# A change to a kernel

A Trainium2 kernel in Tile. Each change is traced through the code before it is run; then its result is given, and at the end why.

## The inputs

From the reference program:

~~~python
D_MODEL = 1024
BATCH = 1
SEQ = 1024
DEPTH = 1
DEC_BATCH = 8
DEC_SEQ = 8
PAST_LEN = 8192
PAGE_SIZE = 128
D_MIX = D_MODEL
RWKV_DIM = D_MIX // 2
RWKV_HEAD = 64
RWKV_HEADS = RWKV_DIM // RWKV_HEAD
LRU_DIM = D_MIX // 4
LRU_BLOCKS = 4
LRU_BLOCK = LRU_DIM // LRU_BLOCKS
CONV_W = 4
LRU_C = 8.0
S5_DIM = D_MIX - RWKV_DIM - LRU_DIM
S5_GROUP = 16
S5_GROUPS = S5_DIM // S5_GROUP
S5_STATE = 64
D_IN = 3 * RWKV_DIM + 2 * LRU_DIM + S5_DIM
LORA_DECAY = 64
LORA_A = 64
LORA_MV = 32
LORA_GATE = 160
N_MEM = 256
MEM_HEADS = 4
MEM_HEAD_DIM = D_MODEL // MEM_HEADS
D_FF = -(-8 * D_MODEL // (3 * 256)) * 256
RMS_EPS = 1e-6
GN_EPS = 64e-5
kernel_name = 'hybrid_rwkv7_rglru_s5_decoder'
~~~

The reference program's inputs, by name, type and shape:

~~~text
x_prompt: float32 [1, 1024, 1024]
x_sample: float32 [8, 8, 1024]
mem_prompt: float32 [1, 256, 1024]
state_shift: float32 [1, 8, 1024]
state_wkv: float32 [1, 8, 8, 64, 64]
state_conv: float32 [1, 8, 3, 256]
state_lru: float32 [1, 8, 256]
state_s5_re: float32 [1, 8, 16, 64]
state_s5_im: float32 [1, 8, 16, 64]
cache_mem_k: float32 [1, 8, 256, 4, 256]
cache_mem_v: float32 [1, 8, 256, 4, 256]
norm_mix: float32 [1, 1024]
w_in: float32 [1, 1024, 2304]
w_out: float32 [1, 1024, 1024]
mu_rkv: float32 [1, 1536]
mu_wag: float32 [1, 3, 1024]
mu_v: float32 [0, 1024]
w0: float32 [1, 512]
w1: float32 [1, 1024, 64]
w2: float32 [1, 64, 512]
a0: float32 [1, 512]
a1: float32 [1, 1024, 64]
a2: float32 [1, 64, 512]
v0: float32 [0, 512]
v1: float32 [0, 1024, 32]
v2: float32 [0, 32, 512]
g1: float32 [1, 1024, 160]
g2: float32 [1, 160, 512]
k_k: float32 [1, 512]
k_a: float32 [1, 512]
r_k: float32 [1, 8, 64]
ln_x_w: float32 [1, 512]
ln_x_b: float32 [1, 512]
conv_w: float32 [1, 4, 256]
conv_b: float32 [1, 256]
lru_wa: float32 [1, 4, 64, 64]
lru_ba: float32 [1, 256]
lru_wi: float32 [1, 4, 64, 64]
lru_bi: float32 [1, 256]
lru_lambda: float32 [1, 256]
s5_a_re: float32 [1, 16, 64]
s5_a_im: float32 [1, 16, 64]
s5_log_dt: float32 [1, 16]
s5_b_re: float32 [1, 16, 64, 16]
s5_b_im: float32 [1, 16, 64, 16]
s5_c_re: float32 [1, 16, 16, 64]
s5_c_im: float32 [1, 16, 16, 64]
s5_d: float32 [1, 256]
s5_w_glu: float32 [1, 256, 512]
s5_b_glu: float32 [1, 512]
norm_mem_q: float32 [1, 1024]
norm_mem_kv: float32 [1, 1024]
mem_wq: float32 [1, 1024, 1024]
mem_wk: float32 [1, 1024, 1024]
mem_wv: float32 [1, 1024, 1024]
mem_wo: float32 [1, 1024, 1024]
norm_ffn: float32 [1, 1024]
ffn_w_up: float32 [1, 1024, 5632]
ffn_w_down: float32 [1, 2816, 1024]
norm_final: float32 [1024]
~~~

## The kernel

This version passes the check below. Parts that the changes do not touch are left out, as marked.

~~~python
import math
from contextlib import ExitStack, contextmanager
import concourse.bass as bass
import concourse.tile as tile
from concourse import mybir
F32 = mybir.dt.float32
F32R = mybir.dt.float32r
AF = mybir.ActivationFunctionType
OP = mybir.AluOpType
AX = mybir.AxisListType
NOSYNC = mybir.DependencyInfo(mybir.DependencyClass.NoSync, mybir.DependencyReason.DATA)
P = 128
T = 1088
W = (576, 512)
OFF = (0, 576)
GX = ([(0, 288), (288, 288)], [(0, 512)])
GH = ([(0, 288), (288, 296)], [(0, 256), (256, 256)])
NFF = 22
DECAY = math.exp(-0.5)
CW = 137
VEC = {}
def _vec_layout():
    names = [('norm_mix', 8), ('norm_mem_q', 8), ('norm_mem_kv', 8), ('norm_ffn', 8), ('norm_final', 8),
             ('mu_rkv', 12), ('mu_wag', 24), ('w0', 4), ('a0', 4), ('k_k', 4), ('k_a', 4), ('r_k', 4),
             ('ln_x_w', 4), ('ln_x_b', 4), ('conv_w', 8), ('conv_b', 2), ('lru_ba', 2), ('lru_bi', 2),
             ('lru_lambda', 2), ('s5_b_glu', 4), ('state_lru', 16), ('state_conv', 48)]
    o = 0
    for n, w in names:
        VEC[n] = (o, w)
        o += w
    return o
NV = _vec_layout()
CST = {}
def _cst_layout():
    o = 0
    for n, w in [('ident', 128), ('ones', 128), ('blk', 128), ('mask', 128), ('maskS', 128), ('rmask', 8),
                 ('ident64', 64), ('ident16', 16), ('scan', 576)]:
        CST[n] = (o, w)
        o += w
    return o
NC_ = _cst_layout()
def body(tc, I, O, dbg=None):
    nc = tc.nc
    V, S, G, TE = nc.vector, nc.scalar, nc.gpsimd, nc.tensor
    es = ExitStack()
    DRAM = bass.MemoryType.DRAM
    PSUM = bass.MemoryType.PSUM
    R, L_ = "right", "left"
    def pool(name, stack, side=None, space=None, bufs=1):
        kw = dict(name=name, bufs=bufs)
        if space is not None:
            kw['space'] = space
        if space != DRAM:
            kw['reuse_waits'] = "tile"
        if side is not None:
            kw['side'] = side
        return stack.enter_context(tc.tile_pool(**kw))
    def act(out, in_, f=AF.Copy, **kw):
        return S.activation(out, in_, f, **kw)
    def stt(out, a, s, b, o0, o1):
        return V.scalar_tensor_tensor(out, a, s, b, op0=o0, op1=o1)
    def tt(out, a, b, op, eng=None):
        return (eng or V).tensor_tensor(out, a, b, op=op)
    def ts(out, a, s1, s2=None, o0=OP.mult, o1=None, eng=None):
        if s2 is None:
            return (eng or V).tensor_scalar(out, a, s1, None, op0=o0)
        return (eng or V).tensor_scalar(out, a, s1, s2, op0=o0, op1=o1)
    def f32(ap):
        return ap.bitcast(F32)
    def bc(ap, shape):
        return ap.to_broadcast(shape)
    def sview(ap):
        return ap.rearrange("p (b t) -> p b t", t=9)[:, :, 1:9]
    def bview(ap):
        return ap.rearrange("p (b t) -> p b t", t=8)
# ... lines 76 to 78 left out
    wp = pool("wp", es, bufs=2)
    CT = []
    def load_c(pl, first, last):
        lo, hi = CST[first][0], sum(CST[last])
        t = pl.tile([P, hi - lo], F32, name="C_" + first)
        ld(t, I['cst'][:, lo:hi])
        CT.append((t, lo, hi))
    def c_(n, a=0, b=None):
        o, w = CST[n]
        for t, lo, hi in CT:
            if lo <= o < hi:
                return t[:, o - lo + a:o - lo + (w if b is None else b)]
    def v_(n, i=None, k=1):
        o, w = VEC[n]
        if i is None:
            return vec[:, o:o + w]
        return vec[:, o + i:o + i + k]
    load_c(cst, 'ident', 'ones')
    vec = cst.tile([P, NV], F32, name="vec")
    ld(vec, I['vec'])
    ident, ones = c_('ident'), c_('ones')
    kc = cst.tile([P, 8], F32, name="kc")
# ... lines 101 to 103 left out
    def load_w(ap, shape=(P, 8, P)):
        raw = wp.tile(list(shape), F32, name="wr", tag="wr")
        ld(raw, ap)
        return wsplit(raw, list(shape))
    def wsplit(raw, shape):
        hi = wp.tile(shape, F32R, name="wh", tag="wh")
        lo = wp.tile(shape, F32R, name="wl", tag="wl")
        act(hi, raw)
        tt(lo, raw, f32(hi), OP.subtract, G)
        return hi, lo
    pace = [[], 0, 1]
    def paced(mi):
        if pace[0]:
            if pace[1] == 0:
                tc.add_manual_dep(mi.ins, pace[0].pop(0).ins.name, NOSYNC, reason="pace")
                pace[1] = pace[2]
            pace[1] -= 1
    @contextmanager
    def behind(marks, head, step):
        pace[:] = [list(marks), head, step]
        yield
        pace[:] = [[], 0, 1]
    def mm3(out, w, x, n, first=True, last=True, **kw):
        for k in range(n):
            (wh, wl), (xh, xl) = w(k), x(k)
            paced(TE.matmul(out, wh, xh, start=first and k == 0, stop=False, **kw))
            paced(TE.matmul(out, wh, xl, start=False, stop=False, **kw))
            paced(TE.matmul(out, wl, xh, start=False, stop=last and k == n - 1, **kw))
    def rsq(out, in_, scale, eps):
        act(out, in_, AF.Ln, scale=scale, bias=eps)
        act(out, out, AF.Exp, scale=-0.5)
    def split(hi, lo, src):
        act(hi, src)
        tt(lo, src, f32(hi), OP.subtract)
    yr = [[dram.tile([P, 2, W[hf]], F32, name=f"yr{hf}{gr}") for gr in range(2)] for hf in range(2)]
    yb = [[dram.tile([P, W[hf]], F32, name=f"yb{hf}{m}") for m in range(2)] for hf in range(2)]
    yc_d = [[dram.tile([P, W[hf]], F32, name=f"yc{hf}{m}") for m in range(2)] for hf in range(2)]
    kscr = dram.tile([8, P, 256], F32, name="kscr")
    vscr = dram.tile([2, P, 1024], F32, name="vscr")
    wag_d = [[[dram.tile([P, W[hf]], F32, name=f"wag{hf}{kd}{p}") for p in range(4)] for kd in range(2)] for hf in range(2)]
    g_d = [dram.tile([P, 4, W[hf]], F32, name=f"g{hf}") for hf in range(2)]
    NCH = (9, 8)
    ar_d = [dram.tile([P, 4, NCH[hf], 2, 64], F32, name=f"ar{hf}") for hf in range(2)]
    bk_d = [dram.tile([P, 4, NCH[hf], 2, 64], F32, name=f"bk{hf}") for hf in range(2)]
    v_d = [dram.tile([P, 4, W[hf]], F32, name=f"v{hf}") for hf in range(2)]
    bv_d = [dram.tile([P, 4, W[hf]], F32, name=f"bv{hf}") for hf in range(2)]
# ... lines 150 to 153 left out
    H, RS = [], []
    for hf, hp in ((0, hpA), (1, hpB)):
        w = W[hf] + (8 if hf == 0 else 0) + 1
        H.append((hp.tile([P, 8, w], F32R, name="HH"), hp.tile([P, 8, w], F32R, name="HL")))
        RS.append(hp.tile([P, w], F32, name="RS"))
# ... lines 159 to 164 left out
    def bst():
        return psB.tile([P, 512], F32, name="bs", tag="bs", bufs=1)
    def mmt():
        return psD.tile([P, 512], F32, name="mm", tag="mm", bufs=2)
    def smt():
        return psS.tile([P, 512], F32, name="s5", tag="s5", bufs=5)
    HA, LA = H[0]
    HB, LB = H[1]
    NG = (GH[0], [(0, 256), (256, 256)])
    for t in H[0]:
        act(t[:, :, 0:1], bc(k_zero[:, :, None], [P, 8, 1]))
    def load_x(hf, gi):
# ... lines 177 to 180 left out
        for k in range(0, 8, 4):
            x = mp.tile([P, 4, 296], F32, name="x", bufs=4)[:, :, :n]
# ... lines 183 to 195 left out
    drv = mc.tile([P, 64], F32, name="drv")
# ... lines 197 to 219 left out
    pcs = [mc.tile([P, 4, 16], F32, name="pcs0"), mc.tile([P, 4, 8], F32, name="pcs1")]
    pa = mc.tile([P, 2, 8, 8], F32, name="pa")
    pas = mc.tile([P, 2, 8, 8], F32, name="pas")
    zlast = mc.tile([P, 12], F32, name="zlast")
    xlast = mc.tile([P, 2, 3], F32, name="xlast")
    hlast = mc.tile([P, 2], F32, name="hlast")
    def hx(hf, c0, n, s=0):
        HH, HL = H[hf]
        c = slice(1 + c0 - s, 1 + c0 - s + n)
        return lambda k: (HH[:, k, c], HL[:, k, c])
    def win(hf, w, evac):
        wh, wl = w
        for c0, n in GH[hf]:
            pt = mmt()
            mm3(pt[:, :n], lambda k: (wh[:, k, :], wl[:, k, :]), hx(hf, c0, n), 8)
            evac(c0, n, min(n, 512 - c0), pt[:, :n], RS[hf][:, 1 + c0:1 + c0 + n])
    zw, za, zl, zgh, zgl, zq = (lp.tile([P, T], F32R, name=n) for n in ("zw", "za", "zl", "zgh", "zgl", "zq"))
    lo64, hi64 = slice(0, 64), slice(64, 128)
    act(zq[96:128], bc(k_zero[96:128], [32, T]))
    LW = []
    for i, (a, b, mus) in enumerate(((0, 128, (0, 1)), (128, 256, (2,)), (256, 288, (2,)))):
        w = b - a
        raw = wp.tile([P, 8, P], F32, name="wr", tag="wr")
        ld(raw[:, :, :w], I['lora1'][:, :, a:b])
        lmu = lp.tile([P, 8, P], F32, name="lmu", bufs=2) if i < 2 else raw[:, :, 32:64]
# ... lines 245 to 248 left out
        if i < 2:
            LW.append((raw, lmu))
        else:
            LW.append((raw,))
        if i == 0:
            load_x(0, 0)
    def split_w(i, k):
        src, w = LW[i][k], (64 if i == 2 else P)
        pl, tg = (lp, ("lh", "ll")) if (i, k) == (1, 0) else (wp, ("wh", "wl"))
        hi = pl.tile([P, 8, P], F32R, name="wh", tag=tg[0])
        lo = pl.tile([P, 8, P], F32R, name="wl", tag=tg[1])
        act(hi[:, :, :w], src[:, :, :w])
        tt(lo[:, :, :w], src[:, :, :w], f32(hi[:, :, :w]), OP.subtract, V if (i, k) == (0, 0) else G)
        return hi, lo
    def combine(i, w, hf, c0, n, p0, p1):
        r1 = slice(32, 64) if i == 2 else slice(0, w)
        t, u = (lp.tile([P, 512], F32, name=nm, bufs=nb) for nm, nb in (("lt", 2), ("lu", 1)))
# ... lines 266 to 270 left out
        if n > m:
            views.append((bview(u[:, m:m + 64]), sview(t[:, m:n])))
        for d, s in views:
            if i == 0:
# ... lines 275 to 294 left out
    def low_rank(i, ws, hf, gs):
        pts = [[smt() for _ in gs] for _ in range(2)]
        for s, (wh, wl) in enumerate(ws):
            for pt, (c0, n) in zip(pts[s], gs):
                mm3(pt[:, :n], lambda k: (wh[:, k, :], wl[:, k, :]), hx(hf, c0, n, s), 8)
        for p0, p1, (c0, n) in zip(*pts, gs):
            combine(i, P, hf, c0, n, p0[:, :n], p1[:, :n])
# ... lines 302 to 316 left out
    for hf in range(2):
        low_rank(1, ws1, hf, GH[hf])
    wh, wl = split_w(2, 0)
    for hf in range(2):
        for c0, n in NG[hf]:
            pt = smt()
            s = 2 if c0 else 1
            mm3(pt[:64, :n + 2], lambda k: (wh[:, k, :64], wl[:, k, :64]), hx(hf, c0, n + 2, s), 8)
            combine(2, 32, hf, c0, n, pt[:32, s:n + s], pt[32:64, s - 1:n + s - 1])
    sho = lp.tile([P, 8, 9], F32, name="sho")
# ... lines 327 to 334 left out
    p5 = sp.tile([P, 536], F32, name="p5")
    ld(p5, I['s5p'])
    are, aim, ldt = p5[:, 0:8], p5[:, 8:16], p5[:, 16:24]
    Bre, Bim, Cre, Cim = (p5[:, 24 + 128 * i:152 + 128 * i].rearrange("p (g q) -> p g q", g=8) for i in range(4))
    q5 = sp.tile([P, 96], F32, name="q5")
# ... lines 340 to 352 left out
    def cmul(ore, oim, xr, xi, yr, yi, t, neg=False):
        tt(ore, xr, yr, OP.mult)
        tt(t, xi, yi, OP.mult)
        tt(ore, ore, t, OP.subtract)
        tt(oim, xr, yi, OP.mult)
        tt(t, xi, yr, OP.mult)
        if neg:
            stt(oim, oim, -1.0, t, OP.mult, OP.subtract)
        else:
            tt(oim, oim, t, OP.add)
    pw = sp.tile([P, 2, 9, 8], F32, name="pw")
    tsm = sp.tile([P, 1152], F32, name="tsm")
    def powers(t, i1):
        for d in (1, 2, 4):
            lo, hi = i1, i1 + d
            n = [P, d, 8]
            cmul(t[:, 0, hi:hi + d], t[:, 1, hi:hi + d], t[:, 0, lo:lo + d], t[:, 1, lo:lo + d],
                 bc(t[:, 0, hi - 1:hi], n), bc(t[:, 1, hi - 1:hi], n),
                 tsm[:, :8 * d].rearrange("p (a b) -> p a b", b=8))
# ... lines 372 to 393 left out
    bb = sp.tile([P, 2, 8, 16], F32, name="bb")
# ... lines 395 to 397 left out
    def pwb(ri, n0, n1):
        return bc(pw[:, ri, n0:n1, :].rearrange("p t g -> p g t")[:, :, :, None], [P, 8, n1 - n0, 16])
    wt5 = sp.tile([P, 8, 2, 8, 16], F32, name="wt5", tag="wt5")
# ... lines 401 to 404 left out
    cq = sk.tile([P, 2, 8, 9, 16], F32, name="cq", tag="cq")
# ... lines 406 to 409 left out
    wend = sk.tile([P, 8, 2, P], F32, name="wend", tag="wend")
# ... lines 411 to 416 left out
    ks = sp.tile([16, 16, P], F32, name="ks", tag="wt5")
    dd = sp.tile([16, 16], F32, name="dd")
# ... lines 419 to 434 left out
    ks_d = dram.tile([16, 16, P], F32, name="ks_d")
    ld(ks_d, ks)
    s5c.close()
    l3 = wp.tile([32, 512], F32, name="l3", tag="wr")
    ld(l3, I['lora3'])
    l3s = lp.tile([P, 512], F32R, name="l3s")
# ... lines 441 to 444 left out
    raw = wp.tile([P, 1024], F32, name="wr", tag="wr")
    ld(raw, I['lora2'])
    l2h = lp.tile([P, 1024], F32R, name="l2h")
    l2g, l2w, l2a = (lp.tile([P, 512], F32R, name=n) for n in ("l2g", "l2w", "l2a"))
# ... lines 449 to 453 left out
    for hf in range(2):
        for p in range(4):
            for kind in range(3):
                t = lp.tile([P, W[hf]], F32, name="wag", tag=("lmu", "wag")[(p + kind) % 2], bufs=2)
                for c0, n in GX[hf]:
# ... lines 459 to 466 left out
                    else:
                        m2 = slice(512 + P * p, 512 + P * p + P)
                        mm3(pt[:, :n], lambda k: (l2h[:, m2], l2g[:, m]), lambda k: (zgh[:, cols], zgl[:, cols]), 1, last=False)
                        TE.matmul(pt[:, :n], l3s[:, m], zq[:, cols], start=False, stop=True)
                        V.tensor_copy(t[:, c0:c0 + n], pt[:, :n])
                ld(wag_d[hf][kind][p] if kind < 2 else g_d[hf][:, p, :], t)
    u_d = dram.tile([2, P, 8, CW], F32, name="u_d")
    for m in range(2):
        w = load_w(I['w_in'][16 + m])
        uv = lp.tile([P, 8 * CW], F32, name="us", tag=("lh", "ll")[m]).rearrange("p (s c) -> p s c", s=8)
        G.memset(uv[:, :, 128:129], 0.0)
        for hf in range(2):
            def evac_u(c0, n, k, pt, rs):
                c = c0 // 8 + 64 * hf
                tt(uv[:, :, c:c + k // 8].rearrange("p s c -> p c s"), bview(pt[:, :k]), bview(rs[:, :k]), OP.mult)
                if n > k:
                    tt(uv[:, :, 129:137].rearrange("p s c -> p c s"), sview(pt[:, k:]), sview(rs[:, k:]), OP.mult)
# ... lines 484 to 487 left out
    EB = {'zb': 2, 'z': 2, 'k': 2, 't': 5}
    def e(name, tag="t"):
        return ep.tile([P, 592 if tag == 'zb' else 576], F32, name=name, tag=tag, bufs=EB[tag])
    sp = pool("s5", s5, R)
    toe = sp.tile([P, 16, P], F32, name="toe", tag="toe")
    G.memset(toe, 0.0)
    U = sp.tile([P, 16, CW], F32, name="U", tag="U")
# ... lines 495 to 498 left out
    XX = sp.tile([P, 2, 8, CW], F32, name="XX", tag="x")
    G.memset(XX[:, :, :, 0:1], 0.0)
    ld(XX[:, :, :, 129:137], I['s5x0'])
    wsm = sp.tile([P, 2, 8, 8], F32, name="wsm")
    tsm = sp.tile([P, 512], F32, name="tsm", tag="th", bufs=2)
# ... lines 504 to 513 left out
    XB = XX[:, :, :, 1:129].rearrange("p r g (k j) -> p r g k j", j=8)
    def cmac(dre, dim, xr, xi, yr, yi, t):
        for d, a, b, op in ((dre, xr, yr, OP.add), (dre, xi, yi, OP.subtract), (dim, xr, yi, OP.add), (dim, xi, yr, OP.add)):
            tt(t, a, b, OP.mult)
            tt(d, d, t, op)
    def swap(ap):
        st = ap.ap[1][0]
        return bass.AP(tensor=ap.tensor, offset=ap[:, 1:2].offset, ap=[ap.ap[0], [-st, 2]] + list(ap.ap[2:]))
    def cmac2(d, x, j, t):
        shape = list(d.shape)
        ex = (lambda ap: ap[:, :, :, None]) if len(shape) == 4 else (lambda ap: ap)
        yr, yi = bc(ex(pa[:, 0:1, j]), shape), bc(ex(pas[:, :, j]), shape)
        tt(t, x, yr, OP.mult)
        tt(d, d, t, OP.add)
        tt(t, swap(x), yi, OP.mult)
        tt(d, d, t, OP.add)
# ... lines 530 to 536 left out
    for g in (slice(0, 4), slice(4, 8)):
        tv = sp.tile([P, 512], F32, name="tsm", tag="th", bufs=2)[:, :420].rearrange("p (g k j) -> p g k j", k=15, j=7)
# ... lines 539 to 541 left out
    s5o = sp.tile([P, 2, 8, 9], F32, name="s5o")
# ... lines 543 to 546 left out
    ys = sp.tile([P, 16, CW], F32, name="ys", tag="y")
# ... lines 548 to 561 left out
    y_d = dram.tile([P, 16, CW], F32, name="y_d")
    ld(y_d, ys)
    gw = sk.tile([P, 2, 512], F32, name="gw", tag="wend")
    ld(gw, I['w_glu'])
    gwh = sp.tile([P, 2, 512], F32R, name="gwh", tag="toe")
    gwl = sk.tile([P, 2, 512], F32R, name="gwl", tag="cq")
    act(gwh, gw)
    tt(gwl, gw, f32(gwh), OP.subtract, G)
    yc = sp.tile([P, 2, 8, CW], F32, name="yc", tag="x")
    gh = sp.tile([P, 2, T], F32R, name="gh", tag="U")
    gl = sp.tile([P, 2, T], F32R, name="gl", tag="y")
# ... lines 573 to 578 left out
    for hf in range(2):
        for m in range(2):
            yo = sp.tile([P, W[hf]], F32, name="yo", tag="yo", bufs=2)
            for c0, n in GX[hf]:
                c = slice(OFF[hf] + c0, OFF[hf] + c0 + n)
                pts = []
                for half in (1, 0):
                    pt = smt()
                    o = 256 * half + P * m
                    mm3(pt[:, :n], lambda k: (gwh[:, k, o:o + P], gwl[:, k, o:o + P]),
                        lambda k: (gh[:, k, c], gl[:, k, c]), 2)
                    pts.append(pt)
                th = sp.tile([P, 512], F32, name="th", bufs=2)
                act(th[:, :n], pts[0][:, :n], AF.Tanh, scale=0.5, bias=bgh[:, 2 + m:3 + m])
# ... lines 593 to 597 left out
    OWN = (slice(0, 64), slice(64, 128))
# ... lines 599 to 605 left out
        def ev(c0, n, m, pt, rs):
            tt(zb[:, 1 + c0:1 + c0 + n], pt, rs, OP.mult)
# ... lines 608 to 617 left out
    def blocksum(hf, src, use):
        for c0, n in GX[hf]:
            pt = bst()
            TE.matmul(pt[:, :n], blk, src[:, c0:c0 + n], start=True, stop=True)
            use(slice(c0, c0 + n), pt[:, :n])
    inv_d = [dram.tile([4, 4, 8, 32, 32], F32, name=f"inv_d{hf}") for hf in range(2)]
    inv_e = [dram.tile([4, 4, 8, 32, 32], F32, name=f"inv_e{hf}") for hf in range(2)]
    sd_d = dram.tile([4, P, 8], F32, name="sd_d")
    sd_e = dram.tile([4, P, 8], F32, name="sd_e")
    off_d = [dram.tile([2, 32, 4, 8, 32], F32, name=f"off_d{hf}") for hf in range(2)]
    def rwkv_operands(hf, gr):
        w = W[hf]
        wide = ep.tile([P, 2, 576], F32, name="nr2", bufs=1)
        nr2 = wide[:, :, :w]
        ks_ = []
        for i in range(2):
            p = 2 * gr + i
            k = zmix(hf, 4 + p, "k")
            ks_.append(k)
            rn = e("rn")[:, :w]
            act(rn, k, AF.Square, scale=v_('k_k', p))
            blocksum(hf, rn, lambda c, pt: ts(nr2[:, i, c], pt, 1e-24, o0=OP.max))
        act(nr2, nr2, AF.Ln, scale=2.0 ** 30)
        act(nr2, nr2, AF.Exp, scale=-0.5, bias=k_ln30)
        for i in range(2):
# ... lines 643 to 652 left out
            L = Pt = f
# ... lines 654 to 659 left out
            if hf == 0:
                V.tensor_copy(pcs[0][:, p, 8:16], Pt[:, 519:576:8])
            cv = lambda ap: ap.rearrange("p (c t) -> p c t", t=64)
            stt(ta, ta, 0.5, Pi, OP.mult, OP.mult)
            tt(Pi, k, Pi, OP.mult)
# ... lines 665 to 676 left out
            xa = ep.tile([P, 8, 64], F32, name="xa", bufs=2)
# ... lines 678 to 682 left out
            if hf == 0:
# ... lines 684 to 687 left out
                xs = ep.tile([P, 64], F32, name="xs", bufs=1)
                tt(xs, pt[:, :64], c_('maskS', 0, 64), OP.mult)
                xd = ep.tile([P, 8], F32, name="xd", bufs=1)
# ... lines 691 to 697 left out
            ld(v_d[hf][:, p, :], v)
            blocksum(hf, r, lambda c, pt: tt(r[:, c], pt, v[:, c], OP.mult))
            ld(bv_d[hf][:, p, :], r)
    lruw = mc.tile([P, 2, 2, P], F32, name="lruw")
    ld(lruw, I['lru_w'])
    def lru(hf, m):
        w = W[hf]
        ext = e("ext", "zb")
        exs = ep.tile([P, 8, 11], F32, name="exs", bufs=1)
# ... lines 707 to 711 left out
        def evac_x(c0, n, k, pt, rs):
            tt(ext[:, 3 + c0:3 + c0 + k], pt[:, :k], rs[:, :k], OP.mult)
            if n > k:
                tt(exs[:, :, 3:11], sview(pt[:, k:]), sview(rs[:, k:]), OP.mult)
# ... lines 716 to 731 left out
        xc = xc[:, :w]
        tha, thi, a, t2, mu = (e(n)[:, :w] for n in ("tha", "thi", "a", "t2", "mult"))
        for c0, n in GX[hf]:
            for k, (t, b) in enumerate(((tha, bah), (thi, bih))):
# ... lines 736 to 739 left out
        act(a, tha, AF.Exp, scale=ns, bias=ns)
        act(t2, tha, AF.Tanh, scale=s, bias=s)
        tt(mu, a, a, OP.mult)
        stt(mu, mu, 1.0, t2, OP.add, OP.mult)
        act(mu, mu, AF.Sqrt, bias=k_tiny)
        if not hf:
# ... lines 746 to 748 left out
        t8 = ep.tile([P, 8], F32, name="t8", bufs=1)
# ... lines 750 to 761 left out
        else:
            V.tensor_copy(hlast[:, m:m + 1], hs[:, 511:512])
            ho = ep.tile([P, 8], F32, name="ho", bufs=1)
# ... lines 765 to 767 left out
        def evac_g(c0, n, k, pt, rs):
            tt(gz[:, c0:c0 + k], pt[:, :k], rs[:, :k], OP.mult)
            if n > k:
                tt(bview(gz[:, 512:576]), sview(pt[:, k:]), sview(rs[:, k:]), OP.mult)
# ... lines 772 to 788 left out
    def pct(n="pp"):
        return pc.tile([P, 512], F32, name=n, tag="pp", bufs=PPB)
    def unit_inverse(Xt, Wt, nu, nb):
        Xv = Xt[:nu, :nb * nb].rearrange("p (s t) -> p s t", t=nb)
        Wv = Wt[:nu, :nb * nb].rearrange("p (s t) -> p s t", t=nb)
        G.memset(Wt[:nu, :nb * nb], 0.0)
        G.memset(Wt[:nu, 0:nb * nb:nb + 1], 1.0)
        tm = ip.tile([P, 256], F32, name="tm")
        for j in range(nb - 1, 0, -1):
            n = [nu, j, nb - j]
            tv = tm[:nu, :j * (nb - j)].rearrange("p (s t) -> p s t", s=j)
            tt(tv, bc(Xv[:, 0:j, j:j + 1], n), bc(Wv[:, j:j + 1, j:nb], n), OP.mult)
            tt(Wv[:, 0:j, j:nb], Wv[:, 0:j, j:nb], tv, OP.add)
    def inverse(hf):
        Xu, Wu = (ip.tile([P, 1024], F32, name=n, tag=n) for n in ("Xu", "Wu"))
# ... lines 804 to 806 left out
        WT = iw.tile([P, 4, 8, 64], F32, name="WT", bufs=WTBUF)
        TZ, XO = (ip.tile([P, 4, 8, 32], F32, name=n, tag=t) for n, t in (("TZ", "Xu"), ("XO", "Wu")))
# ... lines 809 to 833 left out
    def sample_inverse():
        Xu, Wu = ip.tile([64, 64], F32, name="Xs"), ip.tile([64, 64], F32, name="Ws")
        ld(Xu, sd_d.rearrange("i (u s) t -> (i u) (s t)", s=8))
        unit_inverse(Xu, Wu, 64, 8)
        ld(sd_e.rearrange("i (u s) t -> (i u) (s t)", s=8), Wu)
        wd = ip.tile([P, 4, 8], F32, name="wd")
        ld(wd, sd_e.rearrange("i p t -> p i t"))
        WT = iw.tile([P, 4, 64], F32, name="WTS")
        for i in range(4):
            tt(WT[:, i].rearrange("p (b t) -> p b t", t=8), bc(wd[:, i, None, :], [P, 8, 8]),
               bc(c_('rmask')[:, :, None], [P, 8, 8]), OP.mult)
        return WT
    state = [None, None]
    RING = 4
    PPB, CHB, WTBUF = 2, 3, 1
    chs_es = ExitStack()
    class Chunks:
        def __init__(self, hf, side):
            self.hf = hf
            self.es = ExitStack()
            self.marks, self.ds = [], []
            if hf == 0:
                Chunks.p = pool("chunks", chs_es, side)
            else:
                self.es = chs_es
        def t(self, shape, name, bufs=1):
            return self.p.tile(shape, F32, name=name, bufs=bufs)
        def prep(self, c0, n):
# ... lines 862 to 872 left out
            for gr in range(2):
                g2 = slice(2 * gr, 2 * gr + 2)
                AR, BK, vt = ARs[:, g2], BKs[:, g2], vts[:, g2]
                XT = t([P, 2, n, 64], "XT", RING)
                SV = t([P, 2, 2, n, 64], "SV", RING)
# ... lines 878 to 881 left out
                for i in range(2):
                    for j in range(n):
                        for h in range(2):
# ... lines 885 to 887 left out
                            if before:
                                tc.add_manual_dep(mi.ins, before.ins.name, NOSYNC, reason="in turn")
# ... lines 890 to 913 left out
                for h in range(2):
                    x = OWN[1 - h]
                    for j in range(n):
                        act(SV[x, :, h, j, :], pv[64 * j:64 * j + 64, :, 64 * h:64 * h + 64])
                out.append(dict(AR=AR, XT=XT, SV=SV, BKt=BKt))
            return out
        def start(self, ds):
            self.carry = [None, None]
            for gr in range(2):
                SV = ds[gr]['SV']
# ... lines 924 to 934 left out
        def chain(self, u, ds, nx, WT):
# ... lines 936 to 938 left out
            for j in range(2):
# ... lines 940 to 942 left out
                def mark(mi):
                    self.marks.append(mi)
                for gr in range(2):
                    AR, SV = ds[gr]['AR'], ds[gr]['SV']
                    ch = self.ctile()
                    chs.append(ch)
                    for i in range(2):
                        for h in range(2):
# ... lines 951 to 954 left out
                    V.tensor_copy(u0, ch[:, 0])
                    u0s.append(u0)
                for gr in range(2):
                    ch, u0, SV, AR = chs[gr], u0s[gr], ds[gr]['SV'], ds[gr]['AR']
# ... lines 959 to 969 left out
                for gr in range(2):
# ... lines 971 to 986 left out
                    else:
                        so = mc.tile([P, 2, 64], F32, name="S", bufs=4)
# ... lines 989 to 1001 left out
        def ctile(self):
            return pc.tile([P, 4, 2, 64], F32, name="ch", tag="ch", bufs=CHB)
        def ytile(self):
            return self.t([P, 2, 2, 256], "Y")
# ... lines 1006 to 1035 left out
        def sample_chain(self, ds, WT):
# ... lines 1037 to 1039 left out
            CH = []
            for gr in range(2):
                AR, SV = ds[gr]['AR'], ds[gr]['SV']
# ... lines 1043 to 1045 left out
                ch = self.ctile()
                CH.append(ch)
                for i in range(2):
                    for h in range(2):
# ... lines 1050 to 1097 left out
        def begin(self):
            self.ds = [self.prep(2 * u, 2) for u in range(2)]
        def run(self, WT):
            if not self.ds:
                self.begin()
            ds = self.ds
            self.start(ds[0])
            for u in range(4):
                self.chain(u, ds[u], ds[u + 1] if u < 3 else None, WT)
                if u < 2:
                    ds.append(self.prep(2 * u + 4, 2))
        def run_sample(self, WS):
            self.sample_chain(self.prep(8, 1), WS)
    X, A_, XP = [None, None], [None, None], [None, None]
    x_d = [dram.tile([P, 8, W[hf]], F32, name=f"x{hf}") for hf in range(2)]
    post = ExitStack()
    def open_post(hf):
        xp = pool(f"x{hf}", post, R)
        XP[hf] = xp
        X[hf] = xp.tile([P, 8, W[hf]], F32, name="X")
        A_[hf] = pool(f"acts{hf}", post, R)
        for k in range(0, 8, 2):
            ld(X[hf][:, k:k + 2], I['xr'][:, k:k + 2, OFF[hf]:OFF[hf] + W[hf]])
    def ax(hf, name):
        return A_[hf].tile([P, W[hf]], F32R, name=name, tag="a", bufs=16)
    def split_a(hf, src, name):
        hi, lo = ax(hf, name + "h"), ax(hf, name + "l")
        split(hi, lo, src)
        return hi, lo
    def load_a(hf, src, name):
        t = twp.tile([P, 576], F32, name="raw", tag="raw", bufs=RAW)[:, :W[hf]]
        ld(t, src)
        return split_a(hf, t, name)
    def tmp(name):
        return twp.tile([P, 576], F32, name=name, tag="t", bufs=2)
    def acc_tile(i):
        return (twp, twl)[i % 2].tile([P, 576], F32, name="acc", tag="acc")
    class Norm:
        def __init__(self, hf):
            self.hf = hf
            self.pieces = GX[hf]
            self.acc = acc_tile(hf)
        def add(self, kt, c0, n):
            src, acc = X[self.hf][:, kt, c0:c0 + n], self.acc[:, c0:c0 + n]
            if kt == 0:
                act(acc, src, AF.Square)
            else:
                sq = tmp("sq")
                act(sq[:, :n], src, AF.Square)
                tt(acc, acc, sq[:, :n], OP.add)
        def factor(self):
            for c0, n in self.pieces:
                pt = mm_[0]()
                a = self.acc[:, c0:c0 + n]
                TE.matmul(pt[:, :n], ones, a, start=True, stop=True)
                act(a, pt[:, :n], AF.Ln, scale=1.0 / 1024.0, bias=k_rms)
            lo, hi = self.pieces[0][0], sum(self.pieces[-1])
            rs = self.acc[:, lo:hi]
            act(rs, rs, AF.Exp, scale=-0.5)
            return lo, hi, rs
        def finish(self, gname, put):
            lo, hi, rs = self.factor()
            for kt in range(8):
                h = tmp("h")[:, :hi - lo]
                stt(h, X[self.hf][:, kt, lo:hi], v_(gname, kt), rs, OP.mult, OP.mult)
                put(kt, h)
    def project(w, src, hf, evac, behind=None):
        for mt in range(8):
            wh, wl = load_w(w[mt])
            for c0, n in GX[hf]:
                pt = mm_[0]()
                mm3(pt[:, :n], lambda k: (wh[:, k, :], wl[:, k, :]),
                    lambda k: (src[k][0][:, c0:c0 + n], src[k][1][:, c0:c0 + n]), 8)
                if behind:
                    behind()
                    behind = None
                evac(mt, c0, n, pt[:, :n])
    def residual(hf, norm):
        def ev(mt, c0, n, pt):
            x = X[hf][:, mt, c0:c0 + n]
            tt(x, x, pt, OP.add)
            norm.add(mt, c0, n)
        return ev
    def normed(norm, gname, name):
        out = []
        norm.finish(gname, lambda kt, h: out.append(split_a(norm.hf, h, name)))
        return out
    def w_out(hf):
        Y = []
        srcs = [yr[hf][k // 2][:, k % 2, :] for k in range(4)] + [yb[hf][m] for m in range(2)] + [yc_d[hf][m] for m in range(2)]
        for s in srcs:
            Y.append(load_a(hf, s, "y"))
        nm = Norm(hf)
        project(I['w_out'], Y, hf, residual(hf, nm))
        return nm
    def queries(hf, nm):
        Q, hq = [], []
        for kt in range(8):
            hi, lo = ax(hf, "hqh"), ax(hf, "hql")
            act(hi, X[hf][:, kt], AF.Copy, scale=v_('norm_mem_q', kt))
            stt(lo, X[hf][:, kt], v_('norm_mem_q', kt), f32(hi), OP.mult, OP.subtract)
            hq.append((hi, lo))
        def ev(mt, c0, n, pt):
            if c0 == 0:
                Q.append(qp_.tile([P, 576], F32, name="q", tag="q", bufs=8))
            tt(Q[mt][:, c0:c0 + n], pt, nm.acc[:, c0:c0 + n], OP.mult)
        project(I['wq'], hq, hf, ev, nm.factor)
        return Q
    def softmax(pt, tag="", bufs=3):
        m = tp.tile([P, 4], F32, name="st", tag="st" + tag, bufs=4)
        V.tensor_reduce(m[:, 0:1], pt, axis=AX.X, op=OP.max, negate=True)
        ts(m[:, 1:2], m[:, 0:1], 1.0 / 16.0)
        pr = tp.tile([P, 256], F32, name="pr", tag="pr" + tag, bufs=bufs)
        act(pr, pt, AF.Exp, scale=1.0 / 16.0, bias=m[:, 1:2], accum_out=m[:, 2:3])
        V.reciprocal(m[:, 3:4], m[:, 2:3])
        ts(pr, pr, m[:, 3:4])
        return pr
    def sct():
        return ps2.tile([P, 512], F32, name="sc", tag="sc", bufs=2)
    def sst():
        return ps2.tile([P, 512], F32, name="ss", tag="ss", bufs=1)
    def raw_t(name):
        return twp.tile([P, 576], F32, name=name, tag="raw", bufs=RAW)
    RAW = 6
    def pTt():
        return ps2.tile([P, 512], F32, name="pT", tag="pT", bufs=2)
    OA = [None, None]
    def attend(hf, Q):
        OA[hf] = [(ax(hf, "oh"), ax(hf, "ol")) for _ in range(8)]
        for h in range(4):
            kr = tp.tile([P, 2, 256], F32, name="kr", tag="kr")
            ld(kr, kscr[2 * h:2 * h + 2].rearrange("k p m -> p k m"))
            kh, kl, vh, vl = (tp.tile([P, 2, 256], F32R, name=nm) for nm in ("kh", "kl", "vh", "vl"))
            split(kh, kl, kr)
            vr = tp.tile([P, 2, 256], F32, name="vr", tag="kr")
            ld(vr, vscr[:, :, 256 * h:256 * h + 256].rearrange("k p m -> p k m"))
            split(vh, vl, vr)
            for t0 in (0, 256):
                qh = tp.tile([P, 2, 256], F32R, name="qh")
                ql = tp.tile([P, 2, 256], F32R, name="ql")
# ... lines 1238 to 1240 left out
                for s in range(2):
                    sc = sct()
                    tok = slice(P * s, P * s + P)
                    mm3(sc[:, :256], lambda k: (qh[:, k, tok], ql[:, k, tok]), lambda k: (kh[:, k, :], kl[:, k, :]), 2)
                    pr = softmax(sc[:, :256])
                    for mt in range(2):
                        TE.transpose(pT[:, 256 * mt + P * s:256 * mt + P * s + P], pr[:, P * mt:P * mt + P], ident)
                ph = tp.tile([P, 2, 256], F32R, name="ph")
                pl = tp.tile([P, 2, 256], F32R, name="pl")
                split(ph, pl, pT.rearrange("p (m t) -> p m t", m=2))
                po = ps2.tile([P, 2, 256], F32, name="po", tag="po", bufs=1)
                for dt in range(2):
                    dc = slice(P * dt, P * dt + P)
                    mm3(po[:, dt], lambda k: (vh[:, k, dc], vl[:, k, dc]), lambda k: (ph[:, k, :], pl[:, k, :]), 2)
                for dt in range(2):
                    hi, lo = OA[hf][2 * h + dt]
                    split(hi[:, t0:t0 + 256], lo[:, t0:t0 + 256], po[:, dt])
    def attend_sample(Q):
        osb = tp.tile([P, 4, 2, 64], F32, name="osb")
        qsm = tp.tile([P, 8, 64], F32, name="qsm")
        for k in range(8):
            V.tensor_copy(qsm[:, k], Q[k][:, 512:576])
        for b in range(8):
            qp = tp.tile([P, 8, 32], F32, name="qp", bufs=1)
# ... lines 1265 to 1277 left out
            pts = tp.tile([P, 256], F32, name="pr", tag="prs", bufs=2)
# ... lines 1279 to 1286 left out
            ot = tp.tile([P, 256], F32, name="pr", tag="prs", bufs=2)
# ... lines 1288 to 1294 left out
        for k in range(8):
            hi, lo = OA[0][k]
            split(hi[:, 512:576], lo[:, 512:576], osb[:, k // 2, k % 2])
    late_norm = []
    def w_o(hf):
        nm = Norm(hf)
        put = residual(hf, nm)
        def ev(mt, c0, n, pt):
            put(mt, c0, n, pt)
            if c0 + n == W[hf]:
                ld(x_d[hf][:, mt], X[hf][:, mt])
        project(I['wo'], OA[hf], hf, ev, late_norm.pop(0) if late_norm else None)
        return nm
    def slot(hf, i, name):
        if i < 16:
            return ax(hf, name)
        return xs_.tile([P, W[hf]], F32R, name=name, tag=f"x{hf}", bufs=12)
    def blocks(hf, nm):
        rs = nm.factor()[2]
        w = W[hf]
        n = w // 2
        left = list(range(28))
        def pair():
            return [slot(hf, left.pop(0), nm_) for nm_ in ("bh", "bl")]
        M = {q: [None] * 4 for q in ("11", "21", "22", "t1", "t2", "t3", "t4")}
        for k in range(4):
            h1, h2 = (tmp("h")[:, :w] for _ in range(2))
            stt(h1, X[hf][:, k], v_('norm_ffn', k), rs, OP.mult, OP.mult)
            if k % 2 == 0:
                first = pair()
            c = slice(n * (k % 2), n * (k % 2) + n)
            M["11"][k] = [t[:, c] for t in first]
            split(*M["11"][k], h1[:, :n])
            stt(h2, X[hf][:, k + 4], v_('norm_ffn', k + 4), rs, OP.mult, OP.mult)
            ta, tb = (raw_t("bt")[:, :w] for _ in range(2))
            tt(ta[:, :n], h1[:, n:], h1[:, :n], OP.subtract)
            tt(ta[:, n:], h2[:, n:], ta[:, :n], OP.subtract)
            tt(tb[:, :n], h2[:, n:], h1[:, n:], OP.subtract)
            tt(tb[:, n:], h2[:, :n], ta[:, n:], OP.subtract)
            for src, names in ((h2, ("21", "22")), (ta, ("t1", "t2")), (tb, ("t3", "t4"))):
                h, l = pair()
                split(h, l, src)
                for i, q in enumerate(names):
                    M[q][k] = h[:, n * i:n * i + n], l[:, n * i:n * i + n]
        return M
    class Memory:
        def load(self):
            self.es = ExitStack()
            self.p = mp = pool("mem", self.es, R)
            self.h, self.l = [], []
            acc = mp.tile([P, 512], F32, name="macc")
            for i in range(4):
                x = mp.tile([P, 512], F32, name="mx", tag="t", bufs=2)
                xv = x.rearrange("p (k t) -> p k t", k=2)
                ld(xv, I['mem'][:, 2 * i:2 * i + 2])
                h, lo = (qp_.tile([P, 2, 256], F32R, name=nm, tag="q", bufs=8) for nm in ("mh", "ml"))
                for k in range(2):
                    gain = v_('norm_mem_kv', 2 * i + k)
                    act(h[:, k], xv[:, k], AF.Copy, scale=gain)
                    stt(lo[:, k], xv[:, k], gain, f32(h[:, k]), OP.mult, OP.subtract)
                if i == 0:
                    act(acc, x, AF.Square)
                else:
                    act(x, x, AF.Square)
                    tt(acc, acc, x, OP.add)
                self.h.append(h)
                self.l.append(lo)
            pt = mmt()
            for i in range(2):
                TE.matmul(pt[:, :256], ones, acc[:, 256 * i:256 * i + 256], start=i == 0, stop=i == 1)
            self.rs = rs = mp.tile([P, 260], F32, name="mrs")
            act(rs[:, :256], pt[:, :256], AF.Ln, scale=1.0 / 1024.0, bias=k_rms)
            pt = mmt()
            for m in range(2):
                for i in range(2):
                    o = 256 * i + P * m
                    TE.matmul(pt[:, m:m + 1], acc[:, o:o + P], ones[:, 0:1], start=i == 0, stop=i == 1)
            act(rs[:, 256:258], pt[:, 0:2], AF.Ln, scale=1.0 / 1024.0, bias=k_rms)
            act(rs[:, :258], rs[:, :258], AF.Exp, scale=-0.5)
        def keys(self, mts):
            mh, ml = self.h, self.l
            for mt in mts:
                wh, wl = load_w(I['wk'][mt])
                pt = mmt()
                mm3(pt[:, :256], lambda k: (wh[:, k, :], wl[:, k, :]),
                    lambda k: (mh[k // 2][:, k % 2, :], ml[k // 2][:, k % 2, :]), 8)
                t = self.p.tile([P, 512], F32, name="mt", tag="t", bufs=2)[:, :256]
                tt(t, pt[:, :256], self.rs[:, :256], OP.mult)
                ld(kscr[mt], t)
                ld(O['mem_kT'][mt], t)
        def values(self, half):
            mh, ml = self.h, self.l
            pts = [mmt() for _ in range(2)]
            for q in range(4):
                raw = wp.tile([P, 2, 512], F32, name="wr", tag="wr")
                ld(raw, I['wv'][2 * q:2 * q + 2, :, 512 * half:512 * half + 512].rearrange("k p c -> p k c"))
                vh, vl = wsplit(raw, [P, 2, 512])
                for m in range(2):
                    c = slice(m * P, (m + 1) * P)
                    mm3(pts[m], lambda k: (mh[q][:, k, c], ml[q][:, k, c]),
                        lambda k: (vh[:, k, :], vl[:, k, :]), 2, first=q == 0, last=q == 3)
            for m in range(2):
                t = self.p.tile([P, 512], F32, name="mt", tag="t", bufs=2)
# ... lines 1398 to 1400 left out
    M = Memory()
    def pr(d):
        return tc.high_priority(offset=d)
    mm_ = [mmt]
    C0 = Chunks(0, L_)
    WS = sample_inverse()
    C0.run_sample(WS)
    with pr(1500):
        WTA = inverse(0)
# ... lines 1410 to 1415 left out
    with pr(800):
        WTB = inverse(1)
# ... lines 1418 to 1439 left out
    with pr(800):
        QA = queries(0, nm)
# ... lines 1442 to 1444 left out
    at = ExitStack()
    ps2 = pool("ps2", at, space=PSUM)
    mm_[0] = lambda: ps2.tile([P, 512], F32, name="mm", tag="mm", bufs=2)
# ... lines 1448 to 1452 left out
    QB = queries(1, nm)
    with pr(4000):
        attend_sample(QA)
    nmA = w_o(0)
    with pr(4000):
        attend(1, QB)
# ... lines 1459 to 1463 left out
    ps3 = pool("ps3", ff, space=PSUM)
    def mm4():
        return ps3.tile([P, 512], F32, name="mm", tag="mm", bufs=8)
    mm_[0] = mm4
    MB = [None, None]
    def blocks_a():
        MB[0] = blocks(0, nmA)
    late_norm.append(blocks_a)
    with pr(300):
        nmB = w_o(1)
    g_h = [[dram.tile([P, W[hf]], F32, name=f"g{hf}_{f}") for f in range(NFF)] for hf in range(2)]
    ring = [None, None]
    turn = [0, 0, 0]
    def load_raw(ap):
        turn[0] += 1
        i = turn[0] % 6
        if i < 4:
            if ring[0] is None:
                ring[0] = XP[0].tile([P, 8, 576], F32, name="X").rearrange("p a b -> p (a b)")
            raw = ring[0][:, 1024 * i:1024 * i + 1024]
        else:
            raw = wp.tile([P, 8, P], F32, name="wr", tag="wr").rearrange("p a b -> p (a b)")
        ld(raw.rearrange("p (a b) -> p a b", a=8), ap)
        return raw.rearrange("p (a b) -> p a b", a=8)
    def wset(src):
        turn[1] += 1
        i = turn[1] % 8 if MB[1] else turn[1] % 4
        if i < 4:
            st = wp.tile([P, 8, P], F32R, name="st", tag=("wh", "wl")[i % 2])
        else:
            if ring[1] is None:
                ring[1] = XP[1].tile([P, 8, 512], F32R, name="X").rearrange("p a (b c) -> p (a b) c", c=P)
            st = ring[1][:, 8 * (i - 4):8 * (i - 4) + 8]
        hi, lo = st[:, 0:4], st[:, 4:8]
        act(hi, src)
        tt(lo, src, f32(hi), OP.subtract, G)
        return hi, lo
    def up(f, parts):
        g, u = load_raw(I['w_up'][f]), load_raw(I['w_up'][NFF + f])
        a11, a12, a21, a22 = g[:, 0:4], g[:, 4:8], u[:, 0:4], u[:, 4:8]
        N = [w // 2 for w in W]
        A, B, C, Y, P5 = {}, {}, {}, {}, {}
        p5 = raw_t("p5")
        for hf in parts:
            Y[hf] = raw_t("gy")[:, :W[hf]]
            P5[hf] = p5[:, 288 * hf:288 * hf + N[hf]]
        def product(banks, w, q, first, use):
            hi, lo = wset(w)
            for hf in parts:
                n = N[hf]
                if first:
                    banks[hf] = mm4()[:, :n]
                mm3(banks[hf], lambda k: (hi[:, k, :], lo[:, k, :]), lambda k: MB[hf][q][k], 4, first=first,
                    skip_group_check=True)
                use(hf, banks[hf], Y[hf][:, :n], Y[hf][:, n:], P5[hf])
        def sums(x, y, op):
            t = tmp("st")[:, :512].rearrange("p (k m) -> p k m", k=4)
            tt(t, x, y, op)
            return t
        def u1(hf, bank, y1, y2, p5):
            act(y1, bank)
        def u2(hf, bank, y1, y2, p5):
            tt(y1, y1, bank, OP.add)
            act(y1, y1, AF.Silu)
        def u3(hf, bank, y1, y2, p5):
            act(p5, bank)
        def u4(hf, bank, y1, y2, p5):
            act(y2, bank)
        def u5(hf, bank, y1, y2, p5):
            tt(y2, y2, bank, OP.add)
            act(y2, y2, AF.Silu)
        def u6(hf, bank, y1, y2, p5):
            tt(p5, p5, bank, OP.add)
            tt(y2, y2, p5, OP.mult)
        def u7(hf, bank, y1, y2, p5):
            tt(y1, y1, bank, OP.mult)
            ld(g_h[hf][f], Y[hf])
        product(A, a11, "11", True, u1)
        product(B, a12, "21", True, u2)
        s1 = sums(a21, a22, OP.add)
        product(C, s1, "t1", True, u3)
        s2 = sums(s1, a11, OP.subtract)
        product(A, s2, "t2", False, u4)
        product(C, sums(a12, s2, OP.subtract), "22", False, u5)
        product(A, sums(a11, a21, OP.subtract), "t3", False, u6)
        product(A, a22, "t4", False, u7)
    AHEAD = 2
    for f in range(AHEAD):
        up(f, [0])
    MB[1] = blocks(1, nmB)
    for f in range(AHEAD):
        up(f, [1])
    for f in range(AHEAD, NFF):
        up(f, [0, 1])
    for hf in range(2):
        X[hf] = XP[hf].tile([P, 8, W[hf]], F32, name="X")
    def chunk(fs):
        ws, gs = [], ([], [])
        for f in fs:
            raw = wp.tile([P, 1024], F32, name="wr", tag="wr")
            ld(raw, I['w_down'][f])
            halves = []
            for i in range(2):
                h, l = (xs_.tile([P, 512], F32R, name=nm_, tag=f"x{(i + f) % 2}", bufs=12) for nm_ in ("dh", "dl"))
                act(h, raw[:, 512 * i:512 * i + 512])
                tt(l, raw[:, 512 * i:512 * i + 512], f32(h), OP.subtract, G)
                halves.append((h, l))
            ws.append(halves)
            for hf in range(2):
                t = raw_t("gr")[:, :W[hf]]
                ld(t, g_h[hf][f])
                gs[hf].append(split_a(hf, t, "g"))
        return ws, gs
    def down(ch, hf, c0, n, mts=range(8), after=None):
        ws, gs = ch
        for mt in mts:
            pt = mm4()
            m = slice(P * (mt % 4), P * (mt % 4) + P)
            mm3(pt[:, :n], lambda k: [t[:, m] for t in ws[k][mt // 4]],
                lambda k: [t[:, c0:c0 + n] for t in gs[hf][k]], len(ws))
            x = X[hf][:, mt, c0:c0 + n]
            tt(x, x, pt[:, :n], OP.add)
            if after:
                after(mt)
    def inverse_rms(n, parts, rs):
        pt = mm4()
        for i, a in enumerate(parts):
            TE.matmul(pt[:, :n], ones, a, start=i == 0, stop=i == len(parts) - 1)
        rsq(rs, pt[:, :n], 1.0 / 1024.0, k_rms)
    def normalise(late, mts, eng=None):
        hf, c0, n, _, acc = late
        for mt in mts:
            x = X[hf][:, mt, c0:c0 + n]
            tt(x, x, acc, OP.mult, eng)
            if mt % 2:
                ld(O['y'][:, mt - 1:mt + 1, OFF[hf] + c0:OFF[hf] + c0 + n], X[hf][:, mt - 1:mt + 1, c0:c0 + n])
    ch = chunk(range(2))
    for mt in range(8):
        for hf in range(2):
            ld(X[hf][:, mt], x_d[hf][:, mt])
    for mt in range(8):
        for hf in range(2):
# ... lines 1606 to 1609 left out
        for hf in range(2):
# ... lines 1611 to 1614 left out
    for gi, (hf, c0, n) in enumerate([(0, 0, 288), (0, 288, 288), (1, 0, 256), (1, 256, 256)]):
        acc = acc_tile(gi)[:, :n]
        sqs = []
        def square(mt):
# ... lines 1619 to 1621 left out
            else:
                sqs.append(tmp("sq")[:, :n])
                act(sqs[-1], x, AF.Square)
            if mt > 1:
# ... lines 1626 to 1631 left out
        down(ch, hf, c0, n, after=square)
# ... lines 1633 to 1640 left out
OUTS = {'y': (P, 8, T), 'shift': (P, 8, 9), 'wkv_p': (4, P, 64), 'wkv_s': (P, 4, 8, 64), 'conv': (2, P, 9, 3),
        'lru': (2, P, 9), 's5': (P, 2, 8, 9), 'mem_kT': (8, P, 256), 'mem_v': (2, P, 1024)}
def prepare(inputs):
    import numpy as np
    D = {k: np.asarray(v) for k, v in inputs.items()}
    f = np.float32
    def cm(a):
        return np.ascontiguousarray(a.T.reshape(8, P, -1).transpose(1, 0, 2))
    def wt(w):
        kk, m = w.shape
        return np.ascontiguousarray(w.reshape(kk // P, P, m // P, P).transpose(2, 1, 0, 3))
    A = {}
# ... lines 1653 to 1675 left out
    def put(name, a):
        o, w = VEC[name]
        vec[:, o:o + w] = a
# ... lines 1679 to 1689 left out
    def putc(name, a):
        o, w = CST[name]
        cst[:, o:o + w] = a
# ... lines 1693 to 1698 left out
    same = s // 8 == t // 8
# ... lines 1700 to 1708 left out
    def gn(a):
        return a.reshape((8, 2, 64) + a.shape[2:]).transpose((1, 2, 0) + tuple(range(3, a.ndim + 1))).reshape(
            (P, 8) + a.shape[2:])
    ldt = np.broadcast_to(D['s5_log_dt'][0][:, None], (16, 64))
    parts = [gn(D['s5_a_re'][0]), gn(D['s5_a_im'][0]), gn(ldt)]
    parts += [gn(D[n][0]).reshape(P, 128) for n in ('s5_b_re', 's5_b_im')]
    parts += [gn(D[n][0].transpose(0, 2, 1)).reshape(P, 128) for n in ('s5_c_re', 's5_c_im')]
    A['s5p'] = np.ascontiguousarray(np.concatenate(parts, 1))
    A['s5d'] = np.ascontiguousarray(D['s5_d'][0].reshape(16, 16).T)
    A['s5x0'] = np.ascontiguousarray(np.stack(
# ... lines 1719 to 1739 left out
def kernel(**inputs):
    import concourse.bacc as bacc
    from concourse.bass_utils import run_bass_kernel_spmd
    A = prepare(inputs)
    nc = bacc.Bacc("TRN2", target_bir_lowering=False, num_devices=1)
    I = {k: nc.dram_tensor("in_" + k, v.shape, mybir.dt.from_np(v.dtype), kind="ExternalInput").ap()
         for k, v in A.items()}
    O = {k: nc.dram_tensor("out_" + k, s, F32, kind="ExternalOutput").ap() for k, s in OUTS.items()}
    with tile.TileContext(nc, schedule_with_timeline_sim=True) as tc:
        body(tc, I, O)
    r = run_bass_kernel_spmd(nc, [{"in_" + k: v for k, v in A.items()}], core_ids=[0]).results[0]
    return collect({k: r["out_" + k] for k in OUTS})
~~~

## The check

Each version is built for the chip and then run in the instruction-level simulator with its race detector on. The run must end, and the outputs must be finite and agree with the reference within bounds. A version can fail by a data race, a semaphore race, a deadlock, NaN or inf, wrong values, a read of memory that it has not written, or a refusal by the build. The simulator fills memory that was never written with NaN and refuses most reads of bytes that still belong to an earlier tile. Tile gives a tile its slot at its first write; tiles of one tag take their slots in the order in which the code first writes them, while other ready work may be reordered; a deadlock over slots is found when the kernel is built. The race detector takes semaphore waits and drains, with what follows from them, as order. Queue order serves between TensorE's matmuls and transposes, except in the row-tile case below; on another engine it does not order a compute instruction's write after an earlier compute instruction's read, whatever the distance. It also counts as data races, when nothing orders them, two engines on one PSUM bank and 32-partition quadrant, reads included; two matmuls from different row tiles of one tiling mode into one bank and quadrant; and two Pool instructions in which different Q7 cores both read or both write the same 16 partitions, the cores being counted from each operand's start partition. A wait on an engine's compute instruction covers its earlier compute instructions. Most reads of SBUF or PSUM bytes last written under another tensor's name are refused, padding included.

## Change 1, to the kernel above

~~~diff
--- before.py
+++ after.py
@@ -1316,8 +1316,9 @@
         left = list(range(28))
         def pair():
             return [slot(hf, left.pop(0), nm_) for nm_ in ("bh", "bl")]
-        M = {q: [None] * 4 for q in ("11", "21", "22", "t1", "t2", "t3", "t4")}
+        M = MB[hf] = {q: [None] * 4 for q in ("11", "21", "22", "t1", "t2", "t3", "t4")}
         for k in range(4):
+            yield
             h1, h2 = (tmp("h")[:, :w] for _ in range(2))
             stt(h1, X[hf][:, k], v_('norm_ffn', k), rs, OP.mult, OP.mult)
             if k % 2 == 0:
@@ -1336,7 +1337,6 @@
                 split(h, l, src)
                 for i, q in enumerate(names):
                     M[q][k] = h[:, n * i:n * i + n], l[:, n * i:n * i + n]
-        return M
     class Memory:
         def load(self):
             self.es = ExitStack()
@@ -1466,14 +1466,13 @@
         return ps3.tile([P, 512], F32, name="mm", tag="mm", bufs=8)
     mm_[0] = mm4
     MB = [None, None]
-    def blocks_a():
-        MB[0] = blocks(0, nmA)
-    late_norm.append(blocks_a)
+    late_norm.append(lambda: list(blocks(0, nmA)))
     with pr(300):
         nmB = w_o(1)
     g_h = [[dram.tile([P, W[hf]], F32, name=f"g{hf}_{f}") for f in range(NFF)] for hf in range(2)]
     ring = [None, None]
     turn = [0, 0, 0]
+    room = []
     def load_raw(ap):
         turn[0] += 1
         i = turn[0] % 6
@@ -1487,7 +1486,7 @@
         return raw.rearrange("p (a b) -> p a b", a=8)
     def wset(src):
         turn[1] += 1
-        i = turn[1] % 8 if MB[1] else turn[1] % 4
+        i = turn[1] % (8 if room else 4)
         if i < 4:
             st = wp.tile([P, 8, P], F32R, name="st", tag=("wh", "wl")[i % 2])
         else:
@@ -1498,7 +1497,7 @@
         act(hi, src)
         tt(lo, src, f32(hi), OP.subtract, G)
         return hi, lo
-    def up(f, parts):
+    def up(f, parts, between=iter(())):
         g, u = load_raw(I['w_up'][f]), load_raw(I['w_up'][NFF + f])
         a11, a12, a21, a22 = g[:, 0:4], g[:, 4:8], u[:, 0:4], u[:, 4:8]
         N = [w // 2 for w in W]
@@ -1539,18 +1538,22 @@
             tt(y1, y1, bank, OP.mult)
             ld(g_h[hf][f], Y[hf])
         product(A, a11, "11", True, u1)
+        next(between, None)
         product(B, a12, "21", True, u2)
         s1 = sums(a21, a22, OP.add)
         product(C, s1, "t1", True, u3)
         s2 = sums(s1, a11, OP.subtract)
         product(A, s2, "t2", False, u4)
         product(C, sums(a12, s2, OP.subtract), "22", False, u5)
+        next(between, None)
         product(A, sums(a11, a21, OP.subtract), "t3", False, u6)
         product(A, a22, "t4", False, u7)
-    AHEAD = 2
+        next(between, None)
+    AHEAD = 4
+    second = blocks(1, nmB)
     for f in range(AHEAD):
-        up(f, [0])
-    MB[1] = blocks(1, nmB)
+        up(f, [0], second)
+    room.append(True)
     for f in range(AHEAD):
         up(f, [1])
     for f in range(AHEAD, NFF):
~~~

### Trace

1. The diff, hunk by hunk.
   - `blocks`: `M` is also stored in `MB[hf]`, a `yield` opens each of four `k` trips, and `return M` goes. The function becomes a generator. It touches tags "t" (2 buffers), "raw" (6), "a" (16) and "x0"/"x1" (12), and one "mm" bank through `nm.factor()`.
   - `late_norm` gets `lambda: list(blocks(0, nmA))` in place of `blocks_a`.
   - `room = []` is new.
   - `wset`: the choice between modulus 8 and 4 follows `room`, not `MB[1]`. It touches tags "wh", "wl" and `ring[1]` (X bytes of half 1).
   - `up`: parameter `between`, with `next(between, None)` after products 1, 5 and 7.
   - Driver: `AHEAD` 2 becomes 4, `second = blocks(1, nmB)` is passed to the first four `up` calls, then `room.append(True)`.

2. Does the generator run far enough? The first `next` runs `rs = nm.factor()[2]`, sets `MB[1]` and stops at the yield of k=0. The next four run k=0, 1, 2, 3, and the fifth `next` in total ends it. `up(0,[0])` gives three: factor, k=0, k=1. `up(1,[0])` gives k=2 after product 1 and k=3 after product 5. Its third `next`, and those of `up(2)` and `up(3)`, return None. Five of twelve calls are needed, so `MB[1]` is complete before `up(0,[1])` reads `MB[1]["11"]`. The default `iter(())` is one shared object but is always empty, so the later calls get None.

3. Is half 0 complete? `project` calls `behind()` after its first `mm3` inside `w_o(1)`. The lambda builds a list, which drains all four yields and fills `MB[0]`. `MB = [None, None]` is set before `late_norm.append`, so the closure finds it. `nmA` exists by then. `up(0,[0])` reads only `MB[0]`, since `parts` is `[0]`. The list of None results is dropped by `project`, which ignores the return value.

4. Slots taken by the generator for half 1. Pairs: one at k=0, one at k=2, three on each trip, 14 in all, so 28 pops from `range(28)`. The first 16 go to `ax(1)` under "a", the other 12 to "x1" with 12 buffers. The "a" slots held `OA[1]`, last read by the matmuls of `project(I['wo'], OA[1], ...)`, earlier in the code. Counts match exactly, and none of these tiles is used by `up(f,[0])`.

5. Tag "t", 2 buffers: can a suspended product hold a buffer while the generator wants two? In `up`, `s1` is read by `wset` and by `s2`; `s2` by `wset` and by the `a12` sum; that third sum by its `wset`. All these reads are traced before the second `next`. At the first `next` no sum of this call exists. The fourth sum is consumed by `wset` inside product 6, before the third `next`. So `h1, h2` meet two buffers whose readers are all earlier. After trip k=0, the fourth sum waits on `h1`, whose readers are the splits and `ta`, again earlier. Every wait points backward in code order, so no cycle forms here.

6. Tag "raw", 6 buffers, with `gy` and `p5` alive across suspensions. First writes go: gy0 (u1), p5_0 (u3), ta0, tb0 at the second `next`, ta1, tb1 at the third, gy1, ta2, tb2, p5_1, ta3, tb3, gy2, p5_2. At the second `next` of `up(0)` the live ones are gy0, p5_0, ta0, tb0: four. gy0 is freed by `ld(g_h[0][0], ...)` in u7, before gy1 in code; p5_0 in u6, before ta2; gy1 by the u7 of `up(1)`, before gy2. All releases precede in code.

7. PSUM banks, tag "mm", 8 buffers. `up` with one part opens A, B and C. `GX[1]` has one piece, so `factor` opens one more bank for a 512-column matmul while A is held. The order is A0, factor, B0, C0, A1, B1, C1, A2, then B2; A0's bank is finished by u7 of `up(0)`. At most four banks live within one call. Does the factor matmul damage A's open sum, which goes on with `first=False` in "t2", "t3" and "t4"? The Trainium skill states that a starting matmul clears written bits over the 2 KiB bank and the quadrants it writes. Factor has its own bank, since a `[P, 512]` float32 tile fills one. A keeps its bits.

8. The accumulator `nmB.acc`. `acc_tile(1)` is `twl`'s "acc"; `rs` is read on each trip through k=3 in `up(1)`. The next printed user of "acc" is the final loop over `gi`, after all of `up`. `factor` writes `a` by Ln, then Exp over the full 512 columns, before any `stt` reads it.

9. Could `ring[1]` overwrite X[1] while the generator still needs it? The old test was `if MB[1]`, which would turn true at the first `next`, before k=0 reads `X[1]`. The new test is `room`, appended after the loop. Four calls of seven `wset`s leave `turn[1]` at 28, with only indices 0 to 3 used. The first call afterwards has 29 % 8 = 5 and opens `XP[1].tile(... name="X")`. Its slot waits for the readers of the old X[1], the generator's `stt` lines and `ld(x_d[1]...)`, all traced earlier. Rows 8 to 15 of 32 are written by `act` and the GpSimd subtract before the matmuls read them.

10. `ring[0]` opens at the first `load_raw` (turn 1, i=1). X[0]'s readers, `blocks(0)` and the `x_d[0]` stores, lie earlier. Slice end 4096 is under 4608. Indices 4 and 5 share "wr" with two buffers: turn 4 (second load of `up(1)`) and turn 5 (first load of `up(2)`); turn 10 reuses the first after `up(1)` is done.

11. `AHEAD` 4: `up(f,[0])` and `up(f,[1])` for f = 0 to 3, then both parts for 4 to 21. Each `g_h[hf][f]` is written once. `p5[:, 288:544]` for half 1 fits 576. Every factor is recomputed from reloaded `w_up`, so values do not change. In `up(f,[1])`, `Y`, `P5` and the banks have key 1 only, and loops run over `parts` alone.

12. Engine and queue concerns. The GpSimd subtract in `wset` works from partition 0 over SBUF tiles, unchanged. The generator adds no new instruction kind; it moves ScalarE and VectorE ones and the factor matmul, with waits derived from tile accesses. No `with` block spans a yield, so no priority context leaks.

13. Weighing. The riskiest new access is the X[1] read by the interleaved trips beside the ring that reuses those bytes. `room.append(True)` after the loop closes it, with five of twelve resumptions needed. The slot orders of "t", "raw" and "mm" all point backward. The forecast is that the version passes, the remaining doubt being the builder's scheduling.

Verdict before the run: it passes the check (chance of passing: 90 in 100).

### Result

The version passed the check. It also gave the right result on a Trainium2 chip.

## Why change 1 passed

A near version deadlocked:

~~~text
DeadlockException: Deadlock detected!
Tile X_17337 (needed by I-17383, InstDMACopy from kernel.py::1606) is waiting for a slot of tag 'X' (without tag= or offset=, a tile's tag is its name) of pool 'x0' (bufs=1); all of that tag's slots are held by X_12104.
Tile wr_12736 (needed by I-12737, InstDMACopy from kernel.py::1485) is waiting for a slot of tag 'wr' (without tag= or offset=, a tile's tag is its name) of pool 'wp' (bufs=2); all of that tag's slots are held by wr_12291, wr_12472.
Tile h_12186 (needed by I-12192, InstTensorScalarPtr from kernel.py::61) is waiting for a slot of tag 't' of pool 'tw' (bufs=2); all of that tag's slots are held by h_12185, st_12167.
[cut]
~~~

From that version to this one:

~~~diff
--- before.py
+++ after.py
@@ -1545,6 +1545,6 @@
         s2 = sums(s1, a11, OP.subtract)
         product(A, s2, "t2", False, u4)
+        product(C, sums(a12, s2, OP.subtract), "22", False, u5)
         next(between, None)
-        product(C, sums(a12, s2, OP.subtract), "22", False, u5)
         product(A, sums(a11, a21, OP.subtract), "t3", False, u6)
         product(A, a22, "t4", False, u7)
~~~

The riskiest place is the second `next(between, None)` in `up`. Tag "t" has two buffers, and each trip of `blocks` first takes both, for `h1` and `h2`. At that point `s2` still has one reader to come unless `product(C, sums(a12, s2, OP.subtract), "22", False, u5)` has been traced. Here that line stands before the `next`, so the third sum is written and `s2` has all its readers in the code before `h1` and `h2` are first written. Every slot wait then points backward.

The near version has only these two lines exchanged. Its message fits: `h_12186` waits for tag 't' of pool 'tw' (bufs=2), held by `h_12185` and `st_12167`. `st_12167` must be `s2`, since every reader of `s1` stands before `h_12185` in the code: its release needs the subtraction of `a12` and `s2`, whose output tile is first written after `h_12186` in code order, so it cannot have a slot first. The waits of `X_17337` on `X_12104` and of `wr_12736` on two held "wr" tiles likely follow from the stalled chain. The rule, that tiles of one tag get slots in code order of their first writes, is a stated checking rule; the buffer count is in the code.

The trace in hindsight. The forecast was right. Step 5 decided it: it counted two "t" buffers and noted that the reads of `s2` are "traced before the second `next`", which is exactly what the near version lacks. Two lists are short, without harm to the forecast: step 5 leaves the `tb` line out of the readers of `h1`, and it too stands before the fourth sum; step 1 gives one "mm" bank for `nm.factor()`, which holds for half 1, while half 0 has two pieces in `GX[0]` and opens two. Recounted: five of twelve resumptions, 28 pops as 16 plus 12, four live "raw" tiles, 28 `wset` calls and then 29 % 8 = 5. The result settles step 13's doubt about the builder's scheduling, and the chip run also gave the right values.

To carry over. When a generator's instructions are interleaved into a routine that shares a pool tag with it, list at each resumption point the tiles of that tag with readers still to come in code order. Of those, the ones with a reader that first writes a later tile of that tag, plus the tiles the trip needs at once, must fit in `bufs`.
